# Creation of the per-norm and per-feed-forward semaphores in the `Norm` and `Ffn` holder classes

A Trainium2 kernel in raw Bass, reviewed for correctness before it was run.

## The reference

~~~python
import jax, jax.numpy as jnp
from jax import lax
import numpy as np
D_MODEL = 1024
BATCH = 1
SEQ = 512
DEPTH = 2
GRID_W = 64
CTX_LEN = 256
EPS = 1e-6
ROPE_BASE = 10000.0
CHUNK = 64
GLA_HEADS = 4
GLA_DK = D_MODEL // 16
GLA_DV = D_MODEL // 8
GLA_RANK = 16
GLA_TAU = 16.0
MLSTM_HEADS = 4
MLSTM_DH = D_MODEL // 8
MIX_WIDTH = GLA_HEADS * GLA_DV + MLSTM_HEADS * MLSTM_DH
EVEN_SIZES = (GLA_HEADS * GLA_DK, GLA_HEADS * GLA_DK, GLA_HEADS * GLA_DV, GLA_HEADS * GLA_DV, 2 * GLA_RANK,
              MLSTM_HEADS * MLSTM_DH, MLSTM_HEADS * MLSTM_DH, MLSTM_HEADS * MLSTM_DH, MLSTM_HEADS * MLSTM_DH,
              4 * MLSTM_HEADS)
EVEN_IN = sum(EVEN_SIZES)
NA_HEADS = 16
NA_DH = D_MODEL // NA_HEADS
NA_WIN_H = 8
NA_WIN_W = 16
D_FF = ((8 * D_MODEL // 3 + 255) // 256) * 256
FFN_CONV = 3
kernel_name = 'hybrid_gla_mlstm_natten_convffn_dit'
def rms_norm(x, w):
    xf = x.astype(jnp.float32)
    y = xf * lax.rsqrt(jnp.mean(xf * xf, axis=-1, keepdims=True) + EPS)
    return (y * w.astype(jnp.float32)).astype(x.dtype)
def head_rms_norm(h, w):
    return h * lax.rsqrt(jnp.mean(h * h, axis=-1, keepdims=True) + EPS) * w.astype(jnp.float32)
def axial_rope(n_tokens, head_dim):
    pos = jnp.arange(n_tokens, dtype=jnp.int32)
    row = (pos // GRID_W).astype(jnp.float32)
    col = (pos % GRID_W).astype(jnp.float32)
    n_freq = head_dim // 4
    inv_freq = ROPE_BASE ** (-jnp.arange(n_freq, dtype=jnp.float32) / n_freq)
    ang = jnp.concatenate([row[:, None] * inv_freq, col[:, None] * inv_freq], axis=-1)
    return jnp.cos(ang), jnp.sin(ang)
def apply_rope(x, cos, sin):
    half = x.shape[-1] // 2
    x1, x2 = x[..., :half], x[..., half:]
    c = cos[None, :, None, :]
    s = sin[None, :, None, :]
    return jnp.concatenate([x1 * c - x2 * s, x1 * s + x2 * c], axis=-1)
def gla_chunked(q, k, v, log_a, state0):
    B, H, T, dk = q.shape
    dv = v.shape[-1]
    nc = T // CHUNK
    q = q.reshape(B, H, nc, CHUNK, dk)
    k = k.reshape(B, H, nc, CHUNK, dk)
    v = v.reshape(B, H, nc, CHUNK, dv)
    b = jnp.cumsum(log_a.reshape(B, H, nc, CHUNK, dk), axis=3)
    g = b[:, :, :, -1]
    q_dec = q * jnp.exp(b)
    k_dec = k * jnp.exp(-b)
    k_end = k * jnp.exp(g[:, :, :, None, :] - b)
    causal = jnp.tril(jnp.ones((CHUNK, CHUNK), dtype=bool))
    scores = jnp.where(causal, jnp.einsum('bhnid,bhnjd->bhnij', q_dec, k_dec), 0.0)
    o_intra = jnp.einsum('bhnij,bhnjv->bhniv', scores, v)
    kv = jnp.einsum('bhnjd,bhnjv->bhndv', k_end, v)
    def step(s, inp):
        g_n, kv_n = inp
        return jnp.exp(g_n)[..., None] * s + kv_n, s
    s_final, s_start = lax.scan(step, state0, (jnp.moveaxis(g, 2, 0), jnp.moveaxis(kv, 2, 0)))
    o_inter = jnp.einsum('bhnid,nbhdv->bhniv', q_dec, s_start)
    return (o_intra + o_inter).reshape(B, H, T, dv), s_final
def mlstm_chunked(q, k, v, log_i, log_f, state0):
    B, H, T, dh = q.shape
    nc = T // CHUNK
    q = q.reshape(B, H, nc, CHUNK, dh)
    k = k.reshape(B, H, nc, CHUNK, dh)
    v = v.reshape(B, H, nc, CHUNK, dh)
    log_i = log_i.reshape(B, H, nc, CHUNK)
    b = jnp.cumsum(log_f.reshape(B, H, nc, CHUNK), axis=-1)
    g = b[..., -1]
    causal = jnp.tril(jnp.ones((CHUNK, CHUNK), dtype=bool))
    log_d = jnp.where(causal, b[..., :, None] - b[..., None, :] + log_i[..., None, :], -jnp.inf)
    log_w_end = g[..., None] - b + log_i
    m_loc = jnp.max(log_w_end, axis=-1)
    w_end = jnp.exp(log_w_end - m_loc[..., None])
    c_loc = jnp.einsum('bhns,bhnsd,bhnse->bhnde', w_end, k, v)
    n_loc = jnp.einsum('bhns,bhnsd->bhnd', w_end, k)
    def step(carry, inp):
        c_st, n_st, m_st = carry
        g_n, m_loc_n, c_loc_n, n_loc_n = inp
        m_new = jnp.maximum(g_n + m_st, m_loc_n)
        a = jnp.exp(g_n + m_st - m_new)
        w = jnp.exp(m_loc_n - m_new)
        c_new = a[..., None, None] * c_st + w[..., None, None] * c_loc_n
        n_new = a[..., None] * n_st + w[..., None] * n_loc_n
        return (c_new, n_new, m_new), (c_st, n_st, m_st)
    mv = lambda t: jnp.moveaxis(t, 2, 0)
    final, (c_s, n_s, m_s) = lax.scan(step, state0, (mv(g), mv(m_loc), mv(c_loc), mv(n_loc)))
    log_inter = b + jnp.moveaxis(m_s, 0, 2)[..., None]
    m_t = jnp.maximum(log_inter, jnp.max(log_d, axis=-1))
    d_w = jnp.exp(log_d - m_t[..., None])
    inter_w = jnp.exp(log_inter - m_t)
    s = jnp.einsum('bhntd,bhnsd->bhnts', q, k) * d_w
    numer = jnp.einsum('bhnts,bhnse->bhnte', s, v) + inter_w[..., None] * jnp.einsum('bhntd,nbhde->bhnte', q, c_s)
    denom = jnp.sum(s, axis=-1) + inter_w * jnp.einsum('bhntd,nbhd->bhnt', q, n_s)
    h = numer / jnp.maximum(jnp.abs(denom), jnp.exp(-m_t))[..., None]
    return h.reshape(B, H, T, dh), final
def even_project(u, w_in, a_up, a_bias, ml_gate_bias, rope_gla, rope_ml):
    B, T, _ = u.shape
    z = (u @ w_in).astype(jnp.float32)
    splits = np.cumsum(EVEN_SIZES)[:-1].tolist()
    gq, gk, gv, gg, ga, mq, mk, mv, mo, mg = jnp.split(z, splits, axis=-1)
    gq = gq.reshape(B, T, GLA_HEADS, GLA_DK)
    gk = gk.reshape(B, T, GLA_HEADS, GLA_DK)
    mq = mq.reshape(B, T, MLSTM_HEADS, MLSTM_DH)
    mk = mk.reshape(B, T, MLSTM_HEADS, MLSTM_DH)
    if rope_gla is not None:
        gq, gk = apply_rope(gq, *rope_gla), apply_rope(gk, *rope_gla)
        mq, mk = apply_rope(mq, *rope_ml), apply_rope(mk, *rope_ml)
    bhtd = lambda t: t.transpose(0, 2, 1, 3)
    a_pre = jnp.einsum('btzr,zre->zbte', ga.reshape(B, T, 2, GLA_RANK), a_up) + a_bias[:, None, None, :]
    log_a = (jax.nn.log_sigmoid(a_pre) / GLA_TAU).reshape(2, B, T, GLA_HEADS, GLA_DK).transpose(0, 1, 3, 2, 4)
    mg = (mg.reshape(B, T, 2, 2, MLSTM_HEADS) + ml_gate_bias).transpose(2, 3, 0, 4, 1)
    return dict(
        gq=bhtd(gq) * GLA_DK ** -0.5, gk=bhtd(gk), gv=bhtd(gv.reshape(B, T, GLA_HEADS, GLA_DV)), la=log_a, gg=gg,
        mq=bhtd(mq), mk=bhtd(mk) * MLSTM_DH ** -0.5, mv=bhtd(mv.reshape(B, T, MLSTM_HEADS, MLSTM_DH)),
        li=mg[:, 0], lf=jax.nn.log_sigmoid(mg[:, 1]), mo=mo)
def flip_t(t):
    return jnp.flip(t, axis=2)
def gla_bidir(p, init):
    o_f, s_f = gla_chunked(p['gq'], p['gk'], p['gv'], p['la'][0], init[0])
    o_b, s_b = gla_chunked(flip_t(p['gq']), flip_t(p['gk']), flip_t(p['gv']), flip_t(p['la'][1]), init[1])
    return o_f + flip_t(o_b), (s_f, s_b)
def mlstm_bidir(p, init):
    h_f, s_f = mlstm_chunked(p['mq'], p['mk'], p['mv'], p['li'][0], p['lf'][0], init[0])
    h_b, s_b = mlstm_chunked(flip_t(p['mq']), flip_t(p['mk']), flip_t(p['mv']),
                             flip_t(p['li'][1]), flip_t(p['lf'][1]), init[1])
    return h_f + flip_t(h_b), (s_f, s_b)
def even_output(gla_o, ml_h, p, gla_norm_w, ml_norm_w, w_out, dtype):
    B, _, T, _ = gla_o.shape
    go = head_rms_norm(gla_o.transpose(0, 2, 1, 3), gla_norm_w) * jax.nn.silu(p['gg']).reshape(B, T, GLA_HEADS, GLA_DV)
    mo = head_rms_norm(ml_h.transpose(0, 2, 1, 3), ml_norm_w) * jax.nn.sigmoid(p['mo']).reshape(B, T, MLSTM_HEADS, MLSTM_DH)
    y = jnp.concatenate([go.reshape(B, T, -1), mo.reshape(B, T, -1)], axis=-1).astype(dtype)
    return y @ w_out
def even_mixer(u_lat, u_ctx, w_in, w_out, a_up, a_bias, gla_norm_w, ml_gate_bias, ml_norm_w, rope_gla, rope_ml, need_ctx):
    B = u_lat.shape[0]
    p_ctx = even_project(u_ctx, w_in, a_up, a_bias, ml_gate_bias, None, None)
    p_lat = even_project(u_lat, w_in, a_up, a_bias, ml_gate_bias, rope_gla, rope_ml)
    gla0 = jnp.zeros((B, GLA_HEADS, GLA_DK, GLA_DV), jnp.float32)
    ml0 = (jnp.zeros((B, MLSTM_HEADS, MLSTM_DH, MLSTM_DH), jnp.float32),
           jnp.zeros((B, MLSTM_HEADS, MLSTM_DH), jnp.float32),
           jnp.zeros((B, MLSTM_HEADS), jnp.float32))
    gla_c, gla_states = gla_bidir(p_ctx, (gla0, gla0))
    ml_c, ml_states = mlstm_bidir(p_ctx, (ml0, ml0))
    gla_l, _ = gla_bidir(p_lat, gla_states)
    ml_l, _ = mlstm_bidir(p_lat, ml_states)
    y_lat = even_output(gla_l, ml_l, p_lat, gla_norm_w, ml_norm_w, w_out, u_lat.dtype)
    y_ctx = even_output(gla_c, ml_c, p_ctx, gla_norm_w, ml_norm_w, w_out, u_ctx.dtype) if need_ctx else None
    return y_lat, y_ctx
def neighbourhood_tables(rows):
    kh = min(NA_WIN_H, rows)
    kw = NA_WIN_W
    r = np.arange(rows)
    col = np.arange(GRID_W)
    key_r = np.clip(r - kh // 2, 0, rows - kh)[:, None] + np.arange(kh)[None, :]
    key_c = np.clip(col - kw // 2, 0, GRID_W - kw)[:, None] + np.arange(kw)[None, :]
    kr = key_r[:, None, :, None]
    kc = key_c[None, :, None, :]
    idx = kr * GRID_W + kc
    off = ((kr - r[:, None, None, None] + NA_WIN_H - 1) * (2 * NA_WIN_W - 1)
           + (kc - col[None, :, None, None] + NA_WIN_W - 1))
    n_keys = kh * kw
    return (jnp.asarray(idx.reshape(rows, GRID_W, n_keys), jnp.int32),
            jnp.asarray(off.reshape(rows, GRID_W, n_keys), jnp.int32))
def na_mixer(u_lat, u_ctx, w_qkv, w_out, rpb, need_ctx):
    B, T, D = u_lat.shape
    n_ctx = u_ctx.shape[1]
    rows = T // GRID_W
    scale = NA_DH ** -0.5
    heads = lambda z, n, parts: z.reshape(B, n, parts, NA_HEADS, NA_DH).transpose(2, 0, 3, 1, 4)
    q, k, v = heads(u_lat @ w_qkv, T, 3)
    if need_ctx:
        qc, kc, vc = heads(u_ctx @ w_qkv, n_ctx, 3)
    else:
        kc, vc = heads(u_ctx @ w_qkv[:, D:], n_ctx, 2)
    nbr_idx, bias_idx = neighbourhood_tables(rows)
    n_keys = nbr_idx.shape[-1]
    bias = rpb.reshape(NA_HEADS, -1)[:, bias_idx].astype(jnp.float32).transpose(1, 0, 2, 3)
    q_rows = (q * scale).reshape(B, NA_HEADS, rows, GRID_W, NA_DH).transpose(2, 0, 1, 3, 4)
    def row_block(args):
        q_r, idx_r, bias_r = args
        k_n = k[:, :, idx_r]
        v_n = v[:, :, idx_r]
        s = jnp.concatenate([jnp.einsum('bhqd,bhqkd->bhqk', q_r, k_n).astype(jnp.float32) + bias_r,
                             jnp.einsum('bhqd,bhcd->bhqc', q_r, kc).astype(jnp.float32)], axis=-1)
        p = jax.nn.softmax(s, axis=-1).astype(v.dtype)
        return (jnp.einsum('bhqk,bhqkd->bhqd', p[..., :n_keys], v_n)
                + jnp.einsum('bhqc,bhcd->bhqd', p[..., n_keys:], vc))
    o = lax.map(row_block, (q_rows, nbr_idx, bias))
    y_lat = o.transpose(1, 0, 3, 2, 4).reshape(B, T, D) @ w_out
    y_ctx = None
    if need_ctx:
        s_c = jnp.einsum('bhqd,bhkd->bhqk', qc * scale, kc).astype(jnp.float32)
        oc = jnp.einsum('bhqk,bhkd->bhqd', jax.nn.softmax(s_c, axis=-1).astype(vc.dtype), vc)
        y_ctx = oc.transpose(0, 2, 1, 3).reshape(B, n_ctx, D) @ w_out
    return y_lat, y_ctx
def conv_ffn(u, w_up, conv_w, conv_b, w_down):
    a, g = jnp.split(u @ w_up, 2, axis=-1)
    pad = FFN_CONV // 2
    a = lax.conv_general_dilated(a, conv_w[:, None, :].astype(a.dtype), (1,), [(pad, pad)],
                                 dimension_numbers=('NWC', 'WIO', 'NWC'), feature_group_count=D_FF) + conv_b
    return (jax.nn.gelu(a) * g) @ w_down
def setup_inputs(seed: int = 0) -> dict:
    key = jax.random.key(seed)
    ks = jax.random.split(key, 24)
    n_even = (DEPTH + 1) // 2
    n_odd = DEPTH // 2
    D = D_MODEL
    nrm = lambda k, shape, s: jax.random.normal(k, shape, jnp.float32) * s
    in_gate_b = nrm(ks[12], (n_even, 2, 1, MLSTM_HEADS), 0.1)
    fg_gate_b = jnp.linspace(3.0, 6.0, MLSTM_HEADS, dtype=jnp.float32)[None, None, None, :] + nrm(ks[13], (n_even, 2, 1, MLSTM_HEADS), 0.1)
    return {
        'x': nrm(ks[0], (BATCH, SEQ, D), 1.0),
        'c': nrm(ks[1], (BATCH, D), 1.0),
        'ctx': nrm(ks[2], (BATCH, CTX_LEN, D), 1.0),
        'c_ctx': nrm(ks[3], (D,), 1.0),
        'mod_w': nrm(ks[4], (DEPTH, D, 6 * D), 0.5 * D ** -0.5),
        'mod_b': nrm(ks[5], (DEPTH, 6 * D), 0.02),
        'norm_mix_w': 1.0 + nrm(ks[6], (DEPTH, D), 0.02),
        'norm_ffn_w': 1.0 + nrm(ks[7], (DEPTH, D), 0.02),
        'ev_w_in': nrm(ks[8], (n_even, D, EVEN_IN), D ** -0.5),
        'ev_w_out': nrm(ks[9], (n_even, MIX_WIDTH, D), MIX_WIDTH ** -0.5),
        'gla_a_up': nrm(ks[10], (n_even, 2, GLA_RANK, GLA_HEADS * GLA_DK), GLA_RANK ** -0.5),
        'gla_a_bias': nrm(ks[11], (n_even, 2, GLA_HEADS * GLA_DK), 0.1),
        'gla_norm_w': 1.0 + nrm(ks[14], (n_even, GLA_DV), 0.02),
        'ml_gate_bias': jnp.concatenate([in_gate_b, fg_gate_b], axis=2),
        'ml_norm_w': 1.0 + nrm(ks[15], (n_even, MLSTM_DH), 0.02),
        'na_w_qkv': nrm(ks[16], (n_odd, D, 3 * D), D ** -0.5),
        'na_w_out': nrm(ks[17], (n_odd, D, D), D ** -0.5),
        'na_rpb': nrm(ks[18], (n_odd, NA_HEADS, 2 * NA_WIN_H - 1, 2 * NA_WIN_W - 1), 0.05),
        'ffn_w_up': nrm(ks[19], (DEPTH, D, 2 * D_FF), D ** -0.5),
        'ffn_conv_w': nrm(ks[20], (DEPTH, FFN_CONV, D_FF), FFN_CONV ** -0.5),
        'ffn_conv_b': nrm(ks[21], (DEPTH, D_FF), 0.02),
        'ffn_w_down': nrm(ks[22], (DEPTH, D_FF, D), D_FF ** -0.5),
        'final_norm_w': 1.0 + nrm(ks[23], (D,), 0.02),
    }
def reference(x, c, ctx, c_ctx, mod_w, mod_b, norm_mix_w, norm_ffn_w, ev_w_in, ev_w_out, gla_a_up, gla_a_bias,
              gla_norm_w, ml_gate_bias, ml_norm_w, na_w_qkv, na_w_out, na_rpb, ffn_w_up, ffn_conv_w, ffn_conv_b,
              ffn_w_down, final_norm_w):
    T = x.shape[1]
    rope_gla = axial_rope(T, GLA_DK)
    rope_ml = axial_rope(T, MLSTM_DH)
    h, hc = x, ctx
    for layer in range(DEPTH):
        need_ctx = layer < DEPTH - 1
        j = layer // 2
        m_lat = (jax.nn.silu(c) @ mod_w[layer] + mod_b[layer])[:, None, :]
        m_ctx = (jax.nn.silu(c_ctx) @ mod_w[layer] + mod_b[layer])[None, None, :]
        sh1, sc1, g1, sh2, sc2, g2 = jnp.split(m_lat, 6, axis=-1)
        csh1, csc1, cg1, csh2, csc2, cg2 = jnp.split(m_ctx, 6, axis=-1)
        u = rms_norm(h, norm_mix_w[layer]) * (1.0 + sc1) + sh1
        uc = rms_norm(hc, norm_mix_w[layer]) * (1.0 + csc1) + csh1
        if layer % 2 == 0:
            y, yc = even_mixer(u, uc, ev_w_in[j], ev_w_out[j], gla_a_up[j], gla_a_bias[j], gla_norm_w[j],
                               ml_gate_bias[j], ml_norm_w[j], rope_gla, rope_ml, need_ctx)
        else:
            y, yc = na_mixer(u, uc, na_w_qkv[j], na_w_out[j], na_rpb[j], need_ctx)
        h = h + g1 * y.astype(h.dtype)
        u = rms_norm(h, norm_ffn_w[layer]) * (1.0 + sc2) + sh2
        h = h + g2 * conv_ffn(u, ffn_w_up[layer], ffn_conv_w[layer], ffn_conv_b[layer], ffn_w_down[layer])
        if need_ctx:
            hc = hc + cg1 * yc.astype(hc.dtype)
            uc = rms_norm(hc, norm_ffn_w[layer]) * (1.0 + csc2) + csh2
            hc = hc + cg2 * conv_ffn(uc, ffn_w_up[layer], ffn_conv_w[layer], ffn_conv_b[layer], ffn_w_down[layer])
    return rms_norm(h, final_norm_w)
_drawn_inputs = setup_inputs
def setup_inputs(seed=0):
    import zlib
    import numpy as np
    out = dict(_drawn_inputs(seed))
    spreads = {}
    factors = {'norm_mix_w': 6.264,
     'norm_ffn_w': 6.066,
     'gla_a_bias': 8.0,
     'gla_norm_w': 8.0,
     'ml_norm_w': 63.519,
     'na_rpb': 64.0,
     'ffn_conv_b': 8.0,
     'final_norm_w': 8.293}
    for name, (base, spread) in spreads.items():
        noise = np.random.default_rng([zlib.crc32(name.encode()), seed]).standard_normal(out[name].shape)
        drawn = base * np.exp(spread * noise) if base else spread * noise
        out[name] = __import__('jax').numpy.asarray(drawn.astype(out[name].dtype))
    for name, factor in factors.items():
        out[name] = (out[name] * factor).astype(out[name].dtype)
    return out
~~~

## The kernel before

This version passed the check below.

Parts that the change does not touch are left out, as marked.

~~~python
from contextlib import ExitStack, contextmanager
import numpy as np
import concourse.bass as bass
from concourse import mybir
ALU = mybir.AluOpType
ACT = mybir.ActivationFunctionType
AX_X = mybir.AxisListType.X
F32 = mybir.dt.float32
F32R = mybir.dt.float32r
P = 128
D = 1024
KT = D // P
N_CTX, N_LAT = 256, 512
N_TOK = N_CTX + N_LAT
CTX, LAT = slice(0, N_CTX), slice(N_CTX, N_TOK)
TILES = N_TOK // P
GRID_W, GRID_H = 64, N_LAT // 64
EPS = 1e-6
GLA_CHUNK = 64
GLA_DK, ML_DH = 64, 128
HEADS = 4
GLA_PAIRS = HEADS // 2
GLA_TAU = 16.0
NA_HEADS, NA_DH = 16, 64
NA_WIN_W = 16
NA_TILES = N_LAT // P
D_FF = ((8 * D // 3 + 255) // 256) * 256
FT = D_FF // P
M_GROUP = 4
BLOCK = 1024
RAW_SLOTS, SPLIT_SLOTS = 4, 2
N_IN, N_V, N_OUT, N_UP, N_DOWN, N_QK = 21, 8, 8, 2 * FT, FT, 16
S_IN = 0
S_V = S_IN + N_IN
# ... lines 35 to 37 left out
S_QK = S_DOWN0 + N_DOWN
# ... lines 39 to 42 left out
S_END = S_DOWN1 + N_DOWN
MOD_PARTS = 6
MOD_TILES = 2 * MOD_PARTS * KT
MOD_FIRST = 2 * KT
assert MOD_FIRST % 4 == 0 and (MOD_TILES - MOD_FIRST) % 4 == 0
NEG = -1e30
V_NMIX, V_NFFN, V_NFIN = 0, 16, 32
V_MODB = 40
V_GLAN, V_MLN = V_MODB + MOD_TILES, V_MODB + MOD_TILES + 1
V_ABIAS = V_MLN + 1
V_CONV = V_ABIAS + 4
V_GATEB = V_CONV + 2 * FT * 4
V_C = V_GATEB + 2
V_N = V_C + 2 * KT
# ... lines 57 to 87 left out
def build(nc, xT, vecs, consts_d, rope_d, reset_d, a_up_d, na_bias_d, weights, outT):
    ctx = ExitStack()
    with ctx:
        SB0 = 16512
        T = N_TOK * 4
        place = [SB0]
        def at(name, shape, off, dt=F32):
            assert off % 32 == 0
            return nc.alloc_sbuf_tensor_at(name, shape, dt, offset=off)
        def take(name, shape, dt=F32):
            n = 4
            for x in shape[1:]:
                n *= x
            t = at(name, shape, place[0], dt)
            place[0] += (n + 31) // 32 * 32
            return t
        h_off = place[0]
        h = take("h", [P, KT, N_TOK])
        gates = at("gates", [P, KT, N_TOK], h_off)
        u_off = place[0]
        u = take("u", [P, KT, 2, N_TOK], F32R)
        raw = take("raw", [P, RAW_SLOTS, BLOCK])
        wsp = take("wsp", [P, SPLIT_SLOTS, 2, BLOCK], F32R)
        ident = take("ident", [P, P])
        ones = take("ones", [P, P])
        vec = take("vec", [P, V_N])
        modm = take("modm", [P, MOD_TILES, 2])
        amod = take("amod", [P, 4, KT, 2])
        cvec = take("cvec", [P, KT, 2])
        epsc = take("epsc", [P, 1])
        mdec = take("mdec", [P, HEADS])
        mstart = take("mstart", [64, TILES])
        pend = take("pend", [64, TILES])
        ar = place[0]
        AR_END = 229344
        sq = at("sq", [P, 2, N_TOK], ar)
        nt = at("nt", [P, 2, N_TOK], ar + 2 * T)
        rstd = at("rstd", [P, N_TOK], ar + 4 * T)
        fout = at("fout", [P, KT, N_LAT], ar + 5 * T)
        gqk = at("gqk", [P, 4, N_TOK], ar)
        gv = at("gv", [P, TILES, 512], ar + 4 * T)
        mqk = at("mqk", [P, 8, N_TOK], ar + 8 * T)
        mv = at("mv", [P, TILES, 512], ar + 16 * T)
        o0 = ar + 20 * T
        small = at("small", [P, N_TOK], o0)
        tmp = at("tmp", [P, N_TOK], o0 + T)
        reset = at("reset", [P, 2, N_TOK + 1], o0 + 2 * T)
        o1 = o0 + 2 * T + 6176
        cmask = at("cmask", [P, 4, P], o1)
        sel = at("sel", [P, 2, 64], o1 + 2048)
        aup = at("aup", [P, 2, 256], o1 + 2560)
        wend = at("wend", [P, TILES, 64], o1 + 4608)
        gdec = at("gdec", [P, 4, N_TOK // GLA_CHUNK], o1 + 6144)
        o2 = o1 + 6336
        rope = at("rope", [P, 4, N_LAT], o2)
        xs = at("xs", [P, N_LAT], o2 + 8192)
        cum = at("cum", [P, 4, N_TOK], o2 + 10240)
        assert o2 + 10240 + 4 * T <= AR_END
        qd = at("qd", [P, 4, N_TOK], u_off)
        kd = at("kd", [P, 4, N_TOK], u_off + 4 * T)
        gla_o = at("gla_o", [P, HEADS, N_TOK], u_off + 12 * T)
        gsc = at("gsc", [P, 2, 2, GLA_PAIRS, P], o2)
        gktok = at("gktok", [P, 2, 2 * P], o2 + 4096)
        gT = at("gT", [P, 2, GLA_PAIRS, 2, P], o2 + 6144)
        gS = at("gS", [P, 2, GLA_PAIRS, 2, P], o2 + 10240)
        rA = at("rA", [64, N_TOK], u_off + 8 * T)
        rB = at("rB", [64, N_TOK], u_off + 9 * T)
        rP = at("rP", [64, N_TOK], u_off + 10 * T)
        rI = at("rI", [64, N_TOK], u_off + 11 * T)
        mktok = at("mktok", [P, TILES, 512], u_off)
        ml_o = at("ml_o", [P, HEADS, N_TOK], ar)
        mD = at("mD", [P, HEADS, P], o2)
        msc = at("msc", [P, HEADS, P], o2 + 2048)
        mqs = at("mqs", [P, HEADS, P], o2 + 4096)
        mks = at("mks", [P, HEADS, P], o2 + 6144)
        megs = at("megs", [P, HEADS, P], o2 + 8192)
        mden = at("mden", [P, HEADS, P], o2 + 10240)
        mC = at("mC", [P, 2, HEADS, 2 * P], o2 + 12288)
        assert o2 + 12288 + 8192 <= AR_END
        gsq = at("gsq", [P, 2, N_TOK], ar + 4 * T)
        grt = at("grt", [P, 2, N_TOK], ar + 6 * T)
        gy = at("gy", [P, 2, N_TOK], ar + 8 * T)
        PADW = N_TOK + 4
        CW = N_TOK + 2
        L0C = N_CTX + 2
        hid = at("hid", [P, FT, N_TOK], ar)
        f0 = ar + FT * T
        apad = at("apad", [P, 2, PADW], f0)
        conv = at("conv", [P, 2, CW], f0 + 6176)
        gel = at("gel", [P, 2, CW], f0 + 12352)
        hsp = at("hsp", [P, 2, 2, N_TOK], f0 + 18528, F32R)
        assert f0 + 18528 + 4 * T <= AR_END
        naq = at("naq", [P, KT, N_LAT], ar)
        nak = at("nak", [P, KT, N_TOK], ar + 16384)
        nav = at("nav", [P, TILES, D], ar + 16384 + 8 * T)
        n0 = ar + 16384 + 16 * T
        nab = at("nab", [P, 2, NA_TILES, 256], n0)
        nas = at("nas", [P, 2, 512], n0 + 8192)
        nap = at("nap", [P, 2, 4, P], n0 + 12288)
        nay = at("nay", [P, 2, N_LAT], n0 + 16384)
        nast = at("nast", [P, 2, 4], n0 + 20480)
        assert n0 + 20512 <= AR_END
        ps = ctx.enter_context(nc.psum_tensor("ps", [P, 8, 512], F32))
        def sem(name):
            return Signal(ctx.enter_context(nc.semaphore(name)))
        vec_loaded, x_loaded, const_loaded, x_again, out_stored = map(
            sem, ("vec_loaded", "x_loaded", "const_loaded", "x_again", "out_stored"))
        raw_loaded = [sem(f"raw_loaded{i}") for i in range(RAW_SLOTS)]
        bias_loaded = [sem(f"bias_loaded{i}") for i in range(2)]
        hi_ready, lo_ready, block_used = map(sem, ("hi_ready", "lo_ready", "block_used"))
        mod_done, mod_taken, mod_scaled = map(sem, ("mod_done", "mod_taken", "mod_scaled"))
        act_own, dve_own, pool_own = map(sem, ("act_own", "dve_own", "pool_own"))
        ones_ready, c_ready = map(sem, ("ones_ready", "c_ready"))
        class Norm:
            def __init__(self, n):
                self.cx_bank = 5 if n == 1 else 7
                for x in ("sq_ready", "sq_summed", "root_ready", "t_ready", "hi_ready", "lo_ready"):
                    self.__dict__[x] = sem(f"norm{n}_{x}")
        norm = [Norm(n) for n in range(5)]
        (in_act_took, in_dve_took, xs_used, apre_done, apre_taken, apre_log, cum_ready, v_act, v_dve,
         rows_done, rows_taken, row_abs, row_ln, row_lf, row_args, row_exp, wend_turned, wend_ready,
         dec_exp, dec_ready, state_zero) = map(sem, (
             "in_act_took", "in_dve_took", "xs_used", "apre_done", "apre_taken", "apre_log", "cum_ready", "v_act",
             "v_dve", "rows_done", "rows_taken", "row_abs", "row_ln", "row_lf", "row_args", "row_exp",
             "wend_turned", "wend_ready", "dec_exp", "dec_ready", "state_zero"))
        ga_done, gsc_ready, gktok_ready, gkv_done, gS_ready, gT_ready, gi_done, go_taken = map(sem, (
            "ga_done", "gsc_ready", "gktok_ready", "gkv_done", "gS_ready", "gT_ready", "gi_done", "go_taken"))
        ktok_turned, ktok_ready, mC_zero = map(sem, ("ktok_turned", "ktok_ready", "mC_zero"))
        ml_lw, ml_sc, ml_iw, lw_ready, mD_ready, mqs_ready, iw_taken, msc_ready, mks_ready = map(sem, (
            "ml_lw", "ml_sc", "ml_iw", "lw_ready", "mD_ready", "mqs_ready", "iw_taken", "msc_ready", "mks_ready"))
        eg_done, megs_ready, mkv_done, mC_ready, mh_done, mden_ready, mh_taken = map(sem, (
            "eg_done", "megs_ready", "mkv_done", "mC_ready", "mh_done", "mden_ready", "mh_taken"))
        g_sq, g_sum, g_root, g_y, g_hi, g_lo = map(sem, ("g_sq", "g_sum", "g_root", "g_y", "g_hi", "g_lo"))
        class Ffn:
            def __init__(self, n):
                for x in ("pad_zero", "a_taken", "c_ready", "conv_done", "gel_ready", "g_taken", "hh_ready",
                          "hl_ready", "hid_used", "h_updated", "out_updated"):
                    self.__dict__[x] = sem(f"ffn{n}_{x}")
        ffn = [Ffn(n) for n in range(2)]
        (qk_taken, nav_act, nav_dve, s_done, s_ctx, s_lat, neg_max, p_exp, p_ready, p_turned, pt_ready,
         o_done, y_taken, y_hi, y_lo, bias_used) = map(sem, (
             "qk_taken", "nav_act", "nav_dve", "s_done", "s_ctx", "s_lat", "neg_max", "p_exp", "p_ready",
             "p_turned", "pt_ready", "o_done", "y_taken", "y_hi", "y_lo", "bias_used"))
        ORDER = [list(range(TILES)), [1, 0, 5, 4, 3, 2]]
        UNITS = [(n, z, ORDER[z][n]) for n in range(TILES) for z in range(2)]
        seen, FRESH = set(), []
        for _, _, i in UNITS:
            FRESH.append(i not in seen)
            seen.add(i)
        def tile(i):
            return slice(P * i, P * i + P)
        def halves(t):
            return ((CTX, 1), (LAT, 0))
        def blocks(eng_loop, per, count, body, first=4):
            for n in range(min(first, count)):
                body(n, 0)
            turns = (count - first) // 4
            if turns > 0:
                with eng_loop(turns, per) as i:
                    for n in range(first, first + 4):
                        body(n, i)
                for n in range(first + 4 * turns, count):
                    body(n, 0)
        def s_count(s, i):
            return s + 4 * i + 1
        def at_(t, col, off):
            if isinstance(off, int):
                return lambda n: t[:, col + off + n:col + off + n + 1]
            return lambda n: t[:, bass.ds(off + (col + n), 1)]
        def hid_at(k, i, toks, step=8):
            if isinstance(i, int):
                return hid[:, k + step * i, toks]
            return hid[:, bass.ds(i * step + k, 1), toks].rearrange("p a n -> p (a n)")
        def cx_bank(n):
            return ps[:, 2 if n % 2 == 0 else 7, 0:N_CTX]
        block = ctx.enter_context(nc.Block())
        @block.sync
        def _(sp):
            sp.dma_start(vec[:, :], vecs).then_inc(vec_loaded.sem, 16)
            sp.dma_start(h[:, :, :], xT).then_inc(x_loaded.sem, 16)
            def source(r, i):
                if isinstance(i, int):
                    return weights[r + 4 * i]
                return weights[bass.ds(i * 4 + r, 1), :, :].rearrange("a p n -> (a p) n")
            def load(r, i, used, least):
                if used is not None:
                    sp.wait_ge(used.sem, least + 4 * i)
                sp.dma_start(raw[:, r % 4, :], source(r, i)).then_inc(raw_loaded[r % 4].sem, 16)
            def run(a, b, used, least):
                turns = (b - a) // 4
                if turns > 1:
                    with sp.Fori(0, turns) as i:
                        for n in range(4):
                            load(a + n, i, used, least + n)
                    a, least = a + 4 * turns, least + 4 * turns
                for n in range(b - a):
                    load(a + n, 0, used, least + n)
            for r in range(RAW_SLOTS):
                load(r, 0, None, 0)
            sp.dma_start(ident[:, :], consts_d[:, 0:P]).then_inc(const_loaded.sem, 16)
            sp.dma_start(rope[:, :, :], rope_d).then_inc(const_loaded.sem, 16)
            sp.dma_start(sel[:, :, :], consts_d[:, P:2 * P].rearrange("p (a b) -> p a b", a=2)).then_inc(const_loaded.sem, 16)
            sp.dma_start(cmask[:, :, :], consts_d[:, 2 * P:6 * P].rearrange("p (a b) -> p a b", a=4)).then_inc(const_loaded.sem, 16)
            sp.dma_start(reset[:, :, :], reset_d).then_inc(const_loaded.sem, 16)
            sp.dma_start(aup[:, :, :], a_up_d).then_inc(const_loaded.sem, 16)
            m0, ms = MOD_FIRST, MOD_FIRST + S_OUT0
            run(RAW_SLOTS, m0, mod_done, 1)
            run(m0, m0 + 4, mod_done, m0 - 3)
            run(m0 + 4, ms, lo_ready, 1)
            run(ms, ms + 4, lo_ready, S_OUT0 - 3)
            run(ms + 4, MOD_TILES + S_OUT0, mod_done, m0 + 1)
            run(MOD_TILES + S_OUT0, MOD_TILES + S_OUT0 + 4, mod_done, MOD_TILES - 3)
            run(MOD_TILES + S_OUT0 + 4, MOD_TILES + S_END, lo_ready, S_OUT0 + 1)
            for k in range(KT):
                sp.wait_ge(norm[4].t_ready.sem, k + 1)
                sp.dma_start(outT[:, k, :], fout[:, k, :]).then_inc(out_stored.sem, 16)
            sp.wait_ge(out_stored.sem, 16 * KT)
        @block.gpsimd
        def _(pool):
            own = Own(pool)
            pool.memset(ones[:, :], 1.0).then_inc(*own.one(ones_ready))
            pool.memset(epsc[:, :], EPS).then_inc(*own.one(ones_ready))
            def low(s, i):
                pool.wait_ge(*own.last())
                pool.wait_ge(hi_ready.sem, s_count(s, i))
                pool.tensor_tensor(wsp[:, s % 2, 1, :], raw[:, s % 4, :], wsp[:, s % 2, 0, :].bitcast(F32),
                                   ALU.subtract).then_inc(*own.one(lo_ready))
            blocks(own.loop, {lo_ready: 4}, S_OUT0, low)
            blocks(own.loop, {lo_ready: 4}, S_END - S_OUT0, lambda n, i: low(S_OUT0 + n, i))
        @block.scalar
        def _(act):
            own = Own(act)
            def high(s, i=0):
                if isinstance(i, int):
                    if s + 4 * i >= S_END:
                        return
                act.wait_ge(*own.last())
                act.wait_ge(raw_loaded[s % 4].sem, 16 * (raw_index(s) // 4 + 1 + i))
                if s >= 2:
                    act.wait_ge(block_used.sem, s_count(s, i) - 2)
                act.activation(wsp[:, s % 2, 0, :], raw[:, s % 4, :], ACT.Copy).then_inc(*own.one(hi_ready))
            act.wait_ge(vec_loaded.sem, 16)
            act.activation(cvec[:, :, :], vec[:, V_C:V_C + 2 * KT].rearrange("p (k r) -> p k r", r=2),
                           ACT.Silu).then_inc(*own.one(c_ready))
            def normalise(q, idx, A, B, updated, last_tok, permute=False):
                for k in range(KT):
                    act.wait_ge(*own.last())
                    if updated is not None:
                        act.wait_ge(updated.sem, k + 1 if updated is not x_loaded else 16)
                    if k >= 2:
                        act.wait_ge(q.sq_summed.sem, k - 1)
                    act.activation(sq[:, k % 2, last_tok], h[:, k, last_tok], ACT.Square)\
                       .then_inc(*own.one(q.sq_ready))
                act.wait_ge(ones_ready.sem, 2)
                act.wait_ge(q.sq_summed.sem, KT)
                for t, bank, w in ((LAT, 6, N_LAT), (CTX, q.cx_bank, N_CTX)):
                    if t == CTX and last_tok == LAT:
                        continue
                    act.wait_ge(*own.last())
                    act.activation(rstd[:, t], ps[:, bank, 0:w], ACT.Sqrt, bias=epsc[:, 0:1], scale=1.0 / D)\
                       .then_inc(*own.one(q.root_ready))
                if A is None:
                    return
                act.wait_ge(mod_scaled.sem, idx + 1)
                for k in range(KT):
                    act.wait_ge(q.t_ready.sem, k + 1)
                    for t, r in halves(None):
                        if t == CTX and last_tok == LAT:
# ... lines 356 to 360 left out
                    if not permute:
                        act.activation(u[:, k, 0, last_tok], nt[:, k % 2, last_tok], ACT.Copy)\
                           .then_inc(*own.one(q.hi_ready))
                    else:
                        act.activation(u[:, k, 0, CTX], nt[:, k % 2, CTX], ACT.Copy).then_inc(*own.one(act_own))
                        act.wait_ge(*own.last())
                        act.activation(u[:, k, 0, LAT].rearrange("p (g r c) -> p r g c", g=8, c=8),
                                       nt[:, k % 2, LAT].rearrange("p (r g c) -> p r g c", g=8, c=8), ACT.Copy)\
                           .then_inc(*own.one(q.hi_ready))
            def shift(layer, part):
                return lambda k, r: modm[:, (layer * MOD_PARTS + part) * KT + k, r:r + 1]
            high(0)
            high(1)
            normalise(norm[0], 0, amod[:, 0], shift(0, 0), x_loaded, slice(0, N_TOK))
            def log_sigmoid_parts(src_abs, rows, out_signal):
                act.wait_ge(*own.last())
# ... lines 377 to 528 left out
            def feed_forward(q, layer, s_up, s_down, toks):
                lo, w = (0, CW) if layer == 0 else (L0C, N_LAT)
                cv = V_CONV + layer * FT * 4
                def up(n, i):
# ... lines 533 to 536 left out
                    if n % 2 == 0:
                        if n == 0:
                            act.wait_ge(q.pad_zero.sem, 1)
                        if j >= 2:
                            act.wait_ge(q.conv_done.sem, j - 1 + 2 * i)
                            act.wait_ge(q.gel_ready.sem, j - 1 + 2 * i)
                        if layer == 0:
                            act.activation(apad[:, par, 1:1 + N_CTX], cx_bank(0), ACT.Copy)\
                               .then_inc(*own.one(act_own))
                        act.activation(apad[:, par, L0C + 1:L0C + 1 + N_LAT], ps[:, 0, :], ACT.Copy)\
                           .then_inc(*own.one(q.a_taken))
                        act.wait_ge(*own.last())
                        c = at_(vec, cv + 4 * j, 8 * i)
                        act.activation(conv[:, par, lo:lo + w], apad[:, par, lo + 1:lo + 1 + w], ACT.Identity,
                                       bias=c(3), scale=c(1)).then_inc(*own.one(q.c_ready))
                    else:
                        act.wait_ge(q.conv_done.sem, j + 1 + 2 * i)
                        if j >= 2:
                            act.wait_ge(q.g_taken.sem, j - 1 + 2 * i)
                        act.activation(gel[:, par, lo:lo + w], conv[:, par, lo:lo + w], ACT.Gelu_apprx_tanh)\
                           .then_inc(*own.one(q.gel_ready))
                blocks(own.loop, {hi_ready: 4, q.a_taken: 2, q.c_ready: 2, q.gel_ready: 2,
                                  **({act_own: 2} if layer == 0 else {})}, N_UP, up)
                def hidden_high(k, kx, i=0):
                    act.wait_ge(*own.last())
                    if k < 2:
                        act.wait_ge(q.g_taken.sem, FT)
                    if k >= 2 and k % 2 == 0:
                        act.wait_ge(q.hid_used.sem, k // 2 + 4 * i)
                    elif k >= 2:
                        act.wait_ge(block_used.sem, s_down + k // 2 + 4 * i)
                    act.activation(hsp[:, k % 2, 0, toks], hid_at(kx, i, toks), ACT.Copy)\
                       .then_inc(*own.one(q.hh_ready))
                hidden_high(0, 0)
                hidden_high(1, 1)
# ... lines 572 to 580 left out
                for g0 in (0, half):
                    down(g0, 0)
                    with own.loop(2, {q.hh_ready: 8, hi_ready: 4}) as i:
                        for b in range(g0 + 1, g0 + 5):
                            down(b, i)
                    for b in range(g0 + 9, g0 + half):
                        down(b, 0)
            normalise(norm[1], 1, amod[:, 1], shift(0, 3), ffn[0].out_updated, slice(0, N_TOK))
            feed_forward(ffn[0], 0, S_UP0, S_DOWN0, slice(0, N_TOK))
            normalise(norm[2], 2, amod[:, 2], shift(1, 0), ffn[0].h_updated, slice(0, N_TOK), permute=True)
            def qk(n, i, first):
                act.wait_ge(block_used.sem, s_count(S_QK + n, i))
# ... lines 593 to 613 left out
            N_NA = NA_HEADS * NA_TILES
# ... lines 615 to 642 left out
            for m in range(N_OUT):
                act.wait_ge(block_used.sem, S_OUT1 + m + 1)
                high(S_OUT1 + m + 2)
            normalise(norm[3], 3, amod[:, 3], shift(1, 3), ffn[1].out_updated, LAT)
            feed_forward(ffn[1], 1, S_UP1, S_DOWN1, LAT)
            normalise(norm[4], 4, None, None, ffn[1].h_updated, LAT)
        @block.vector
        def _(dve):
# ... lines 651 to 667 left out
            def normalise(q, last_tok, permute=False, final=False):
                roots = 2 if last_tok != LAT else 1
                dve.wait_ge(q.root_ready.sem, roots)
                if own.newest:
                    dve.wait_ge(*own.last())
                dve.reciprocal(rstd[:, last_tok], rstd[:, last_tok]).then_inc(*own.one(dve_own))
                for k in range(KT + 1):
                    if k < KT:
                        dve.wait_ge(*own.last())
                        if final:
                            dve.scalar_tensor_tensor(out=fout[:, k, :], in0=h[:, k, LAT],
                                                     scalar=vec[:, V_NFIN + k:V_NFIN + k + 1], in1=rstd[:, LAT],
                                                     op0=ALU.mult, op1=ALU.mult).then_inc(*own.one(q.t_ready))
                            continue
                        dve.tensor_tensor(nt[:, k % 2, last_tok], h[:, k, last_tok], rstd[:, last_tok], ALU.mult)\
                           .then_inc(*own.one(q.t_ready))
                    if k >= 1 and not final:
                        e = k - 1
                        dve.wait_ge(q.hi_ready.sem, e + 1)
                        dve.wait_ge(*own.last())
                        if not permute:
                            dve.tensor_tensor(u[:, e, 1, last_tok], nt[:, e % 2, last_tok],
                                              u[:, e, 0, last_tok].bitcast(F32), ALU.subtract)\
                               .then_inc(*own.one(q.lo_ready))
                        else:
                            dve.tensor_tensor(u[:, e, 1, CTX], nt[:, e % 2, CTX],
# ... lines 694 to 696 left out
                            dve.tensor_tensor(grid(u[:, e, 1, LAT]),
                                              nt[:, e % 2, LAT].rearrange("p (r g c) -> p r g c", g=8, c=8),
                                              grid(u[:, e, 0, LAT].bitcast(F32)), ALU.subtract)\
                               .then_inc(*own.one(q.lo_ready))
            dve.wait_ge(vec_loaded.sem, 16)
            take_mod(0)
            dve.wait_ge(x_loaded.sem, 16)
            normalise(norm[0], slice(0, N_TOK))
            def running_sum(zp):
                dve.wait_ge(apre_log.sem, zp + 1)
# ... lines 707 to 894 left out
            def add_out(q, s0, layer):
                for m in range(N_OUT):
# ... lines 897 to 902 left out
                    dve.scalar_tensor_tensor(out=h[:, m, LAT], in0=ps[:, m % 2, :], scalar=gate_of(layer, 2, m, 0),
                                             in1=h[:, m, LAT], op0=ALU.mult, op1=ALU.add)\
                       .then_inc(*own.one(q.out_updated))
            def feed_forward(q, layer, s_up, s_down, toks):
                lo, w = (0, CW) if layer == 0 else (L0C, N_LAT)
                cv = V_CONV + layer * FT * 4
                dve.wait_ge(*own.last())
                for c0 in (0, N_CTX + 1, L0C):
                    dve.memset(apad[:, :, c0:c0 + 1], 0.0).then_inc(*own.one(dve_own))
                dve.memset(apad[:, :, PADW - 1:PADW], 0.0).then_inc(*own.one(q.pad_zero))
                def up(j, i):
                    par = j % 2
                    c = at_(vec, cv + 4 * j, 8 * i)
                    dve.wait_ge(q.c_ready.sem, j + 1 + 2 * i)
                    dve.wait_ge(*own.last())
                    dve.scalar_tensor_tensor(out=conv[:, par, lo:lo + w], in0=apad[:, par, lo:lo + w], scalar=c(0),
# ... lines 919 to 921 left out
                    dve.scalar_tensor_tensor(out=conv[:, par, lo:lo + w], in0=apad[:, par, lo + 2:lo + 2 + w],
                                             scalar=c(2), in1=conv[:, par, lo:lo + w], op0=ALU.mult, op1=ALU.add)\
                       .then_inc(*own.one(q.conv_done))
                    dve.wait_ge(q.gel_ready.sem, j + 1 + 2 * i)
                    dve.wait_ge(block_used.sem, s_up + 2 * j + 2 + 4 * i)
                    if layer == 0:
                        dve.tensor_tensor(hid_at(j, i, CTX, 2), gel[:, par, 0:N_CTX], cx_bank(1), ALU.mult)\
                           .then_inc(*own.one(dve_own))
                    dve.tensor_tensor(hid_at(j, i, LAT, 2), gel[:, par, L0C:L0C + N_LAT], ps[:, 1, :], ALU.mult)\
                       .then_inc(*own.one(q.g_taken))
                for j in range(2):
                    up(j, 0)
                with own.loop((FT - 2) // 2, {q.conv_done: 2, q.g_taken: 2, dve_own: 4 if layer == 0 else 2}) as i:
                    for j in range(2, 4):
                        up(j, i)
                def hidden_low(k, kx, i=0):
                    dve.wait_ge(q.hh_ready.sem, k + 1 + 8 * i)
                    dve.wait_ge(*own.last())
                    dve.tensor_tensor(hsp[:, k % 2, 1, toks], hid_at(kx, i, toks),
                                      hsp[:, k % 2, 0, toks].bitcast(F32), ALU.subtract)\
                       .then_inc(*own.one(q.hl_ready))
                for g in range(2):
                    k0 = FT * g
                    for kx in range(6):
                        hidden_low(k0 + kx, kx)
                    with own.loop((FT - 6) // 8, {q.hl_ready: 8}) as i:
                        for kx in range(6, 14):
                            hidden_low(k0 + kx, kx, i)
# ... lines 950 to 952 left out
                    for mm in range(M_GROUP):
# ... lines 954 to 960 left out
                        dve.scalar_tensor_tensor(out=h[:, m, LAT], in0=ps[:, mm, :], scalar=gate_of(layer, 5, m, 0),
                                                 in1=h[:, m, LAT], op0=ALU.mult, op1=ALU.add)\
                           .then_inc(*own.one(q.h_updated))
            dve.wait_ge(x_again.sem, 16)
            add_out(ffn[0], S_OUT0, 0)
            normalise(norm[1], slice(0, N_TOK))
            feed_forward(ffn[0], 0, S_UP0, S_DOWN0, slice(0, N_TOK))
            normalise(norm[2], slice(0, N_TOK), permute=True)
            for cg in range(2):
                dve.wait_ge(block_used.sem, S_V1 + 4 * cg + 4)
# ... lines 971 to 973 left out
            N_NA = NA_HEADS * NA_TILES
            for un in range(N_NA + 2):
# ... lines 976 to 1005 left out
                if un < N_NA:
# ... lines 1007 to 1010 left out
                    dve.tensor_scalar(nas[:, x, :], nas[:, x, :], nast[:, x, 2:3], None, ALU.mult)\
                       .then_inc(*own.one(p_ready))
            add_out(ffn[1], S_OUT1, 1)
            normalise(norm[3], LAT)
            feed_forward(ffn[1], 1, S_UP1, S_DOWN1, LAT)
            normalise(norm[4], LAT, final=True)
        @block.tensor
        def _(pe):
            own = Own(pe)
            def modulation(m):
                r = mod_raw_index(m)
                pe.wait_ge(raw_loaded[r % 4].sem, 16 * (r // 4 + 1))
                if m == 0:
                    pe.wait_ge(c_ready.sem, 1)
                if m % 16 == 0 and m:
                    pe.wait_ge(mod_taken.sem, m // 16)
# ... lines 1027 to 1030 left out
            def normalise(q, last_tok):
                for k in range(KT):
                    pe.wait_ge(q.sq_ready.sem, k + 1)
                    for t, bank, w in ((CTX, q.cx_bank, N_CTX), (LAT, 6, N_LAT)):
                        if t == CTX and last_tok == LAT:
                            continue
                        mm = pe.matmul(ps[:, bank, 0:w], ones[:, :], sq[:, k % 2, t], start=(k == 0), stop=(k == KT - 1))
                    mm.then_inc(*own.one(q.sq_summed))
            PASSES = ((0, 0), (0, 1), (1, 0))
            def features(s, i, lat, cx, x, ready=None):
                pe.wait_ge(lo_ready.sem, s_count(s, i))
                for k in range(KT):
                    if ready is not None:
# ... lines 1044 to 1051 left out
            def tokens(s, b, taken):
                pe.wait_ge(lo_ready.sem, s + 1)
                for kk in range(2):
                    k = 2 * b + kk
# ... lines 1056 to 1067 left out
            pe.wait_ge(mod_taken.sem, 1)
            normalise(norm[0], slice(0, N_TOK))
            def projection(n, i=0):
                if n >= 2:
                    pe.wait_ge(in_act_took.sem, n - 1 + 4 * i)
                if 3 <= n <= 14:
                    pe.wait_ge(in_dve_took.sem, n - 2 + 4 * i)
                features(S_IN + n, i, ps[:, n % 2, :], cx_bank(n), u, norm[0].lo_ready if n == 0 else None)
            def decay_inputs(zp):
                b = 3 + 2 * (zp % 2)
# ... lines 1078 to 1211 left out
            def out_projection(q, s0, layer, ready):
# ... lines 1213 to 1215 left out
                for m in range(N_OUT):
                    if m >= 2:
                        pe.wait_ge(q.out_updated.sem, m - 1)
                    features(s0 + m, 0, ps[:, m % 2, :], cx_bank(m) if layer == 0 else None, u)
            def feed_forward(q, n, layer, s_up, s_down, toks):
                pe.wait_ge(n.lo_ready.sem, KT)
                def up(b, i):
                    if b >= 2:
                        pe.wait_ge((q.g_taken if b % 2 else q.a_taken).sem, b // 2 + 2 * i)
                    features(s_up + b, i, ps[:, b % 2, :], cx_bank(b) if layer == 0 else None, u)
                blocks(own.loop, {block_used: 4}, N_UP, up)
                def down(b, i):
                    g, first = b // (FT // 2), b % (FT // 2) == 0
                    end = b % (FT // 2) == FT // 2 - 1
                    pe.wait_ge(lo_ready.sem, s_count(s_down + b, i))
                    for kk in range(2):
                        pe.wait_ge(q.hl_ready.sem, 2 * b + kk + 1 + 8 * i)
                        for mm_ in range(M_GROUP):
                            if first and kk == 0 and g == 1 and mm_ % 2 == 0:
                                pe.wait_ge(q.h_updated.sem, mm_ + 2)
                            if first and kk == 0 and g == 0 and mm_ == 0:
                                pe.wait_ge(q.g_taken.sem, FT)
                            lat = ps[:, mm_, :]
                            cx = ps[:, 4 + mm_ // 2, 256 * (mm_ % 2):256 * (mm_ % 2) + 256]
# ... lines 1240 to 1247 left out
                        if kk == 0:
                            mm.then_inc(*own.one(q.hid_used))
                        else:
                            mm.then_inc(*own.one(block_used))
                half = FT // 2
                for g0 in (0, half):
                    down(g0, 0)
                    with own.loop(2, {block_used: 4, q.hid_used: 4}) as i:
                        for b in range(g0 + 1, g0 + 5):
                            down(b, i)
                    for b in range(g0 + 9, g0 + half):
                        down(b, 0)
            out_projection(ffn[0], S_OUT0, 0, g_lo)
            normalise(norm[1], slice(0, N_TOK))
            feed_forward(ffn[0], norm[1], 0, S_UP0, S_DOWN0, slice(0, N_TOK))
            normalise(norm[2], slice(0, N_TOK))
            pe.wait_ge(norm[2].lo_ready.sem, KT)
            for n in range(N_QK):
                if n >= 2:
# ... lines 1267 to 1274 left out
            N_NA = NA_HEADS * NA_TILES
            for un in range(N_NA + 2):
# ... lines 1277 to 1301 left out
                if un >= 2:
# ... lines 1303 to 1313 left out
                    mm.then_inc(*own.one(o_done))
            out_projection(ffn[1], S_OUT1, 1, y_lo)
            normalise(norm[3], LAT)
            feed_forward(ffn[1], norm[3], 1, S_UP1, S_DOWN1, LAT)
            normalise(norm[4], LAT)
def rope_table():
    pos = np.arange(N_LAT)
# ... lines 1321 to 1369 left out
def kernel(**inputs):
# ... lines 1371 to 1422 left out
    aps = [nc.dram_tensor(k, a.shape, mybir.dt.from_np(a.dtype), kind="ExternalInput").ap() for k, a in arrays.items()]
    out = nc.dram_tensor("out_0", (P, KT, N_LAT), F32, kind="ExternalOutput").ap()
# ... lines 1425 to 1429 left out
~~~

## The change

The two small classes that hold the semaphores of the five norms and the two feed-forward blocks now assign each semaphore to a named attribute, instead of filling `self.__dict__` from a tuple of strings. Every attribute can then be found by a text search, and its hardware name stands beside it. The set of semaphores, their names and the order in which they are allocated are meant to stay as they were, so the engine programs are unchanged.

~~~diff
--- before.py
+++ after.py
@@ -200,10 +200,14 @@
         ones_ready, c_ready = map(sem, ("ones_ready", "c_ready"))
         class Norm:
             def __init__(self, n):
                 self.cx_bank = 5 if n == 1 else 7
-                for x in ("sq_ready", "sq_summed", "root_ready", "t_ready", "hi_ready", "lo_ready"):
-                    self.__dict__[x] = sem(f"norm{n}_{x}")
+                self.sq_ready = sem(f"norm{n}_sq_ready")
+                self.sq_summed = sem(f"norm{n}_sq_summed")
+                self.root_ready = sem(f"norm{n}_root_ready")
+                self.t_ready = sem(f"norm{n}_t_ready")
+                self.hi_ready = sem(f"norm{n}_hi_ready")
+                self.lo_ready = sem(f"norm{n}_lo_ready")
         norm = [Norm(n) for n in range(5)]
         (in_act_took, in_dve_took, xs_used, apre_done, apre_taken, apre_log, cum_ready, v_act, v_dve,
          rows_done, rows_taken, row_abs, row_ln, row_lf, row_args, row_exp, wend_turned, wend_ready,
          dec_exp, dec_ready, state_zero) = map(sem, (
@@ -219,11 +223,19 @@
             "eg_done", "megs_ready", "mkv_done", "mC_ready", "mh_done", "mden_ready", "mh_taken"))
         g_sq, g_sum, g_root, g_y, g_hi, g_lo = map(sem, ("g_sq", "g_sum", "g_root", "g_y", "g_hi", "g_lo"))
         class Ffn:
             def __init__(self, n):
-                for x in ("pad_zero", "a_taken", "c_ready", "conv_done", "gel_ready", "g_taken", "hh_ready",
-                          "hl_ready", "hid_used", "h_updated", "out_updated"):
-                    self.__dict__[x] = sem(f"ffn{n}_{x}")
+                self.pad_zero = sem(f"ffn{n}_pad_zero")
+                self.a_taken = sem(f"ffn{n}_a_taken")
+                self.c_ready = sem(f"ffn{n}_c_ready")
+                self.conv_done = sem(f"ffn{n}_conv_done")
+                self.gel_ready = sem(f"ffn{n}_gel_ready")
+                self.g_taken = sem(f"ffn{n}_g_taken")
+                self.hh_ready = sem(f"ffn{n}_hh_ready")
+                self.hl_ready = sem(f"ffn{n}_hl_ready")
+                self.hid_used = sem(f"ffn{n}_hid_used")
+                self.h_updated = sem(f"ffn{n}_h_updated")
+                self.out_updated = sem(f"ffn{n}_out_updated")
         ffn = [Ffn(n) for n in range(2)]
         (qk_taken, nav_act, nav_dve, s_done, s_ctx, s_lat, neg_max, p_exp, p_ready, p_turned, pt_ready,
          o_done, y_taken, y_hi, y_lo, bias_used) = map(sem, (
              "qk_taken", "nav_act", "nav_dve", "s_done", "s_ctx", "s_lat", "neg_max", "p_exp", "p_ready",
~~~

## The check

The check is the build for the chip, then a run in the instruction-level simulator with its race detector on. The run must end, and the outputs must be finite and agree with the reference within bounds. The ways it can end:

A. it passes
B. a data race: two accesses to the same memory (SBUF, PSUM or DRAM) that nothing orders, a PSUM bank conflict among them
C. a semaphore race: a wait that different increments can meet, or an increment or clear that is not ordered with a wait and can change what the wait sees
D. deadlock or hang: instructions wait on each other for ever, whether the build finds the cycle, the simulator stops, or the run times out
E. NaN or inf turns up in an output or on the way
F. wrong values: finite, but they differ from the reference by more than the check allows
G. a read of memory that was never written or still holds another tile's data, or an access out of bounds
H. the build refuses the kernel: no space, an operand or instruction that the hardware rules do not allow, or a check of the builder such as low-precision accumulation
I. the chip stops the program with an error

## The review, before the run

The diff touches only the bodies of `Norm.__init__` and `Ffn.__init__`. No engine block, buffer offset, PSUM bank, wait or increment is edited. The question is whether the objects the engines see are the same as before.

**Attribute sets.** The old `Norm` tuple was sq_ready, sq_summed, root_ready, t_ready, hi_ready, lo_ready. The new body assigns those six, in that order. The old `Ffn` tuple was pad_zero, a_taken, c_ready, conv_done, gel_ready, g_taken, hh_ready, hl_ready, hid_used, h_updated, out_updated. The new body assigns those eleven, in that order. `self.cx_bank = 5 if n == 1 else 7` stays. Every use of `q.` or `n.` in the shown code names one of these, so no AttributeError is expected.

**One semaphore per attribute.** The dangerous fault would be two attributes sharing one `Signal`, or one semaphore name used twice. Each line calls `sem(...)` separately, and each string matches its attribute. The near pairs were compared letter by letter: `hh_ready`/`hl_ready`, `h_updated`/`out_updated`, `a_taken`/`g_taken`, `sq_ready`/`sq_summed`, and `hi_ready`/`lo_ready`. None is crossed or duplicated. A crossed string would change only a label, since the engines reach a semaphore through the attribute.

**Name scope.** `hi_ready`, `lo_ready` and `c_ready` also exist as locals of `build`. The new lines write `self.hi_ready` and so on, which rebinds no local. The weight-split waits such as `pool.wait_ge(hi_ready.sem, s_count(s, i))` still reach the outer signal. The prefixes `norm{n}_` and `ffn{n}_` keep the allocated names distinct. `sem` is a closure variable of `build` and `n` is the parameter, as before. No attribute begins with two underscores, so there is no name mangling. Neither class shows slots, properties or a `__setattr__`, so plain assignment fills the same `__dict__`.

**Number and order of semaphores.** 5 × 6 + 2 × 11 = 52 before and after, allocated at the same two points of `build`. The pressure on the 256 hardware semaphores is unchanged, and so is any numbering that follows allocation order.

**Loop bookkeeping.** Dicts such as `{q.hh_ready: 8, hi_ready: 4}` are keyed by `Signal` objects. Those objects remain distinct, so no two keys merge and no per-trip count is lost.

**Counts for the renamed holders.** D_FF is 2816, so FT = 22 and N_UP = 44.
- `a_taken` and `c_ready` on the scalar engine: 2 in the first four blocks plus 10 turns × 2, giving 22.
- `conv_done` and `g_taken` on the vector engine: 2 + 10 × 2 = 22, which meets `pe.wait_ge(q.g_taken.sem, FT)`.
- `hl_ready`: two groups of 6 + 2 × 8 = 22, giving 44. The last wait, `2 * b + kk + 1` at b = 21, kk = 1, is 44.
- `h_updated` and `out_updated`: 8 each, against a largest wait of `k + 1` = 8 in the next norm.
- `norm[4].t_ready`: 8 increments from the `fout` writes, against the output DMAs' waits 1 to 8. Its hi and lo signals are allocated and unused, as before.

**Memory, layout and numerics.** No operand, dtype, shape or ordering changed. The aliases over `u_off` and `ar` keep the same guards, and the accumulation flags are untouched. The earlier version passed with the same instruction stream.

The place that deserves the least trust is the eleven-line `Ffn` list, where a missing or doubled line would be easiest to overlook. It was matched against every use in the shown scalar, vector and tensor `feed_forward` and `out_projection` code and is complete. The elided lines could only break by using an attribute outside the old tuples, which the earlier version would not have had either.

A 97%, B 0.5%, C 0.5%, D 0.5%, E 0.2%, F 0.4%, G 0.2%, H 0.6%, I 0.1%.

Forecast: A

## The result

The version passed the check.

## Which parts matter

Each of these was run through the same check:

- the change without its part at lines 204 to 205 (from `for x in ("sq_ready", "sq_summed", "root_ready", "t_ready", "hi_ready"`) of the kernel before: passed the check
- the change without its part at lines 223 to 225 (from `for x in ("pad_zero", "a_taken", "c_ready", "conv_done", "gel_ready", `) of the kernel before: passed the check

## Why

The change rewrites how two holder classes fill their attributes. It holds if the engines find the same distinct semaphores under the same attribute names, and if nothing else in the build depends on how they were assigned.

**Attribute sets.** The removed `Norm` loop ran over `"sq_ready", "sq_summed", "root_ready", "t_ready", "hi_ready", "lo_ready"`. The six new lines assign exactly those, in that order. The removed `Ffn` tuple had eleven names, from `pad_zero` to `out_updated`, and the eleven new lines match it in order. A missing line would leave a use such as `pe.wait_ge(q.g_taken.sem, FT)` without its attribute, which would stop the build with a Python error.

**Distinct signals.** Each new line makes its own call of `sem(...)`, and `sem` enters a fresh `nc.semaphore(name)`. The sensitive pair is `hh_ready` and `hl_ready`. The scalar engine raises the first after writing `hsp[:, k % 2, 0, toks]`. The vector engine raises the second after writing the low half. The tensor engine waits on `q.hl_ready.sem` before its matmuls. Had both attributes held one signal, the scalar engine's increments could have met that wait before the low half was written (not run).

**Instances.** The names carry `{n}`, and the calls run once per object in `norm = [Norm(n) for n in range(5)]` and `ffn = [Ffn(n) for n in range(2)]`. Every norm therefore counts from its own zero. Waits such as `act.wait_ge(q.sq_summed.sem, KT)` need that. A `sq_summed` shared between norms would already stand at 8 when the second norm began (not run). What a repeated name would do in the builder is not shown.

**Scope.** `hi_ready`, `lo_ready` and `c_ready` are also locals of `build`. The new lines write `self.hi_ready`, so the weight-split wait `pool.wait_ge(hi_ready.sem, s_count(s, i))` still reaches the outer signal. Dropping `self.` from one line would only make a local of `__init__` and leave the attribute absent.

**Counts.** The total stays at 5 × 6 + 2 × 11 = 52, allocated at the same two places. FT is 22, so the vector engine raises `g_taken` 2 + 10 × 2 = 22 times, which the wait for `FT` needs. `hl_ready` rises twice 6 + 2 × 8, that is 44, and the last wait at b = 21, kk = 1 asks for 44. None of these waits or increments is edited.

**What the runs decide.** The full change passed. It also passed with the `Norm` part left out, and with the `Ffn` part left out. The version before had passed with both loops. So all four combinations of old and new form meet the check, and neither part leans on the other.

**What stays open.** The runs do not compare the instruction streams or the semaphore numbers. That these are identical is inferred from the printed code. The body of `Signal` is not printed, so its use as a key in dicts like `{q.hh_ready: 8, hi_ready: 4}` is confirmed only by the passes.

## On a chip

The pass was in a simulator, and no run on a chip is shown. The PSUM page of the Trainium skill says that two engines on one bank and quadrant at once raise an error and that the hardware does not arbitrate between them, so the kernel still depends on its semaphore waits there. By the code, this change edits none of those waits.

## The review in hindsight

The forecast was right. The step that decided it was the one-to-one match of the two old tuples with the new lines, together with the remark that "Each line calls `sem(...)` separately". That closes two ways such an edit can change the engines' program: a lost attribute, and two attributes on one signal. The check that `self.hi_ready` does not rebind the outer `hi_ready` was right too.

The recounts of `g_taken`, `hl_ready` and `h_updated` are correct, but they carry little weight here. The waits and increments are the same text in the version that had passed.

One claim went a little further than the printed code. "Those objects remain distinct, so no two keys merge" takes for granted how `Signal` hashes and compares, and its body is not printed. The safer ground is that the change leaves `Signal` and those dicts alone, so their behaviour is as it was before.

## What to carry to other kernels

When a loop that creates semaphores is written out by hand, match the old list of names with the new lines one to one. Check that each line makes its own semaphore, keeps the instance number in its name, and assigns to the object rather than to a local of the same name. Check too that the order of allocation is kept and that no wait or increment is edited. Here every combination of old and new form passed.
